# A change to a kernel

A Trainium2 kernel in raw Bass. Each change is traced through the code before it is run; then its result is given, and at the end why.

## The inputs

From the reference program:

~~~python
D_MODEL = 1024
BATCH = 1
SEQ = 2048
DEPTH = 1
DEC_BATCH = 8
DEC_SEQ = 16
PAST_LEN = 128
CHUNK = 64
D_MIX = D_MODEL
D_A = D_MIX // 2
D_B = D_MIX - D_A
N_GROUPS_A = 4
GROUP_DIM_A = D_A // N_GROUPS_A
GMLP_CHUNK = 128
N_HEADS_B = 8
HEAD_DIM_B = D_B // N_HEADS_B
LEFT_CHUNKS = 8
BAND = (LEFT_CHUNKS + 1) * CHUNK
MAX_REL = 128
N_REL = 2 * MAX_REL + 1
D_IN = 3 * D_A + 4 * D_B
ALPHA = (2 * DEPTH) ** 0.25
BETA = (8 * DEPTH) ** -0.25
LN_EPS = 1e-5
kernel_name = "hybrid_gmlp_bandattn_stream_step"
_drawn_inputs = setup_inputs
def setup_inputs(seed: int = 0) -> dict:
    key = jax.random.key(seed)
    ks = jax.random.split(key, 13)
    kv_past = min(LEFT_CHUNKS * CHUNK, PAST_LEN)
    def nrm(k, shape):
        return jax.random.normal(k, shape, jnp.float32)
    return {
        'x_prompt': nrm(ks[0], (BATCH, SEQ, D_MODEL)),
        'x_sample': nrm(ks[1], (DEC_BATCH, DEC_SEQ, D_MODEL)),
        'cache_k': nrm(ks[2], (DEPTH, DEC_BATCH, kv_past, N_HEADS_B, HEAD_DIM_B)),
        'cache_v': nrm(ks[3], (DEPTH, DEC_BATCH, kv_past, N_HEADS_B, HEAD_DIM_B)),
        'w_in': nrm(ks[4], (DEPTH, D_MODEL, D_IN)) * (D_MODEL ** -0.5),
        'w_sgu': nrm(ks[5], (DEPTH, N_GROUPS_A, GMLP_CHUNK, GMLP_CHUNK)) * (GMLP_CHUNK ** -0.5),
        'b_sgu': 1.0 + 0.1 * nrm(ks[6], (DEPTH, N_GROUPS_A, GMLP_CHUNK)),
        'ln_v_g': 1.0 + 0.1 * nrm(ks[7], (DEPTH, D_A)),
        'ln_v_b': 0.02 * nrm(ks[8], (DEPTH, D_A)),
        'rel_bias': 0.2 * nrm(ks[9], (DEPTH, N_HEADS_B, N_REL)),
        'w_out': nrm(ks[10], (DEPTH, D_MIX, D_MODEL)) * (D_MIX ** -0.5 * BETA),
        'ln_g': 1.0 + 0.1 * nrm(ks[11], (DEPTH, D_MODEL)),
        'ln_b': 0.02 * nrm(ks[12], (DEPTH, D_MODEL)),
    }
def setup_inputs(seed=0):
    import zlib
    import numpy as np
    out = dict(_drawn_inputs(seed))
    spreads = {}
    factors = {'b_sgu': 4.051, 'ln_v_b': 2.957, 'rel_bias': 8.0, 'ln_b': 2.906}
    for name, (base, spread) in spreads.items():
        noise = np.random.default_rng([zlib.crc32(name.encode()), seed]).standard_normal(out[name].shape)
        drawn = base * np.exp(spread * noise) if base else spread * noise
        out[name] = __import__('jax').numpy.asarray(drawn.astype(out[name].dtype))
    for name, factor in factors.items():
        out[name] = (out[name] * factor).astype(out[name].dtype)
    return out
~~~

## The kernel

This version passes the check below. Parts that the changes do not touch are left out, as marked.

~~~python
import numpy as np
import concourse.bass as bass
from concourse import mybir
from contextlib import ExitStack
P = 128
D = 1024
KC = D // P
SEQ = 2048
SB, SN = 8, 16
T = SEQ + SB * SN
TILES = T // P
PTILES = SEQ // P
GRP = 4
HD = 64
HEADS = 8
PAST = 128
SKEYS = PAST + SN
WIN = 640
CLIP = 128
REL = 6 * P
KEEP = 512
# ... lines 22 to 34 stand in the diff
GROUPS += [("z", 2), ("z", 3)] + [("v", g) for g in range(GRP)]
NGROUPS = len(GROUPS)
# ... lines 37 to 43 stand in the diff
SPLITS_IN.update({(23, 0): [24], (23, 1): [25], (23, 2): [26], (23, 3): [27]})
V_EARLY = 9
def projections():
    events = [("chunk", i, c) for c in range(NCH) for i in range(2)]
    events += [("va", t) for t in range(TILES)]
    events += [("chunk", i, c) for i in SINGLE for c in range(NCH)]
    return events + [("v", t) for t in range(TILES)]
EVENTS = projections()
DONE = {event: n + 1 for n, event in enumerate(EVENTS)}
def banks():
    place, used, chunk = {}, [0] * NCH, 0
    for event in EVENTS:
        if event[0] == "chunk":
            b, chunk = chunk % NCH, chunk + 1
        else:
            b = event[1] % 4 if event[0] == "va" else 1 + 2 * (event[1] % 2)
# ... lines 60 to 62 left out
BANK, BANK_USED = banks()
def stores():
    place, count, turn = {}, [0] * 4, 0
    for event in EVENTS:
# ... lines 67 to 70 left out
        elif event[0] == "va":
            slots = [2 + event[1] % 2] + ([0] if event[1] == TILES - 1 else [])
# ... lines 73 to 75 left out
        place[event] = [(s, count[s]) for s in slots]
        for s in slots:
            count[s] += 1
    return place, count
STAGED, STORES = stores()
OPENING_STORES = [len(range(s, 2 * NCH, 4)) for s in range(4)]
# ... lines 82 to 101 left out
UNITS = unit_order()
NU = len(UNITS)
PLACE = {(kind, a, b): u for u, (kind, a, b) in enumerate(UNITS)}
def heads_of(u):
    return 2 if UNITS[u][0] == "pair" else 1
def turned_groups(u):
    kind, t, _ = UNITS[u]
    return -(-2 * key_tiles(t) // 4) if kind == "pair" else 2
def before(count):
    out = [0]
    for u in range(NU):
        out.append(out[-1] + count(u))
    return out
HEADS_BEFORE = before(heads_of)
GROUPS_BEFORE = before(turned_groups)
STREAMS_BEFORE = before(lambda u: UNITS[u][0] == "stream")
TILES_BEFORE = before(lambda u: UNITS[u][0] == "pair" and UNITS[u][2] == GRP - 1)
def gate_step(tile):
    return PLACE["pair", tile, GRP - 1] + 2
V_STEPS = 2 * (TILES - V_EARLY)
STEPS = V_STEPS + 4 * TILES
ORDER = [*range(PTILES - 1), PTILES, PTILES - 1]
START = [V_STEPS + 4 * n for n in range(TILES)]
# ... lines 125 to 131 stand in the diff
        return [(0, 1, 0), (0, 3, P)]
    if t < 4:
        return [(0, t + 1, 0)]
    first = (t - 4) % KR
    n = min(5, KR - first)
    n = 3 if n == 5 else n
    return [(first, n, 512 - n * P), ((first + n) % KR, 5 - n, 512)]
def score_columns(t):
    return (key_runs(t)[0][2], 512 if t == 2 else key_tiles(t) * P)
def skewed(s_skew, heads, queries, past, keys):
# ... lines 142 to 144 left out
def hybrid_stream_step(nc, x, x_t, w_all, w_o, w_sgu, b_sgu, ln_v_g, ln_v_b, rel_rev, ln_g, ln_b,
# ... lines 146 to 150 left out
    with ctx:
        def dram(name, shape, dt=f32):
            return nc.dram_tensor(name, shape, dt).ap()
        def sem(name):
            return ctx.enter_context(nc.semaphore(name))
# ... lines 156 to 165 left out
        x_at = [2 * KC * 4 * t0 for t0, _ in CHUNKS]
        xh = [at(f"xh{c}", x_at[c], [KC, n], f32r) for c, (_, n) in enumerate(CHUNKS)]
        xl = [at(f"xl{c}", x_at[c] + 4 * KC * n, [KC, n], f32r) for c, (_, n) in enumerate(CHUNKS)]
        x_raw = [at(f"x_raw{c}", x_at[c] + 4 * KC * n, [KC, n]) for c, (_, n) in enumerate(CHUNKS)]
        ring_at = 2 * KC * 4 * T
        ring = at("ring", ring_at, [5, 2, KC, P], f32r)
        raw = [at(f"raw{s}", ring_at + 8192 * s + 4096, [KC, P]) for s in range(5)]
# ... lines 173 to 175 left out
        big_w, big_raw = at("big_w", u_at, [2, KC, P], f32r), at("big_raw", u_at + 4096, [KC, P])
# ... lines 177 to 200 left out
        low, den, rden = (at(name, x_at[1] + 32256 + 64 * j, [4]) for j, name in enumerate(("low", "den", "rden")))
# ... lines 202 to 204 left out
        v = [at(f"v{s}", a, [512]) for s, a in enumerate((mixb_at, mixb_at + 2048, wt_at, wt_at + 2048, u_at + 5120, kf_at))]
        wo_h = [at("wo_h0", x_at[2], [KC, 512], f32r), at("wo_h1", x_at[4], [KC, 512], f32r)]
        yr = [at(f"yr{s}", x_at[2] + 16384 + 4096 * s, [KC, P]) for s in range(2)]
        wo_l = [at("wo_l0", x_at[3], [KC, 512], f32r), at("wo_l1", ring_at, [KC, 512], f32r)]
        wo_raw = [at("wo_raw0", x_at[3], [KC, 512]), at("wo_raw1", ring_at, [KC, 512])]
        yh = [at(f"yh{s}", x_at[3 + s] + 16384, [KC, P], f32r) for s in range(2)]
        yl = [at(f"yl{s}", x_at[3 + s] + 20480, [KC, P], f32r) for s in range(2)]
# ... lines 212 to 221 left out
        s_ps = [ctx.enter_context(nc.psum_tensor(f"s_ps{h}", [P, 1024], f32)) for h in range(2)]
        pt_ps = [ctx.enter_context(nc.psum_tensor(f"pt_ps{e}", [P, 4, P], f32)) for e in range(2)]
        o_ps = ctx.enter_context(nc.psum_tensor("o_ps", [P, 512], f32))
        out_ps = ctx.enter_context(nc.psum_tensor("out_ps", [P, 512], f32))
        bank = [s_ps[0][:, 0:512], s_ps[0][:, 512:1024], s_ps[1][:, 0:512], s_ps[1][:, 512:1024],
                pt_ps[0][:].rearrange("p g t -> p (g t)")]
        mix_ps = [o_ps, out_ps]
        const_ready = sem("const_ready")
        zeroed = sem("zeroed")
        par_loaded = sem("par_loaded")
        blocks_loaded = sem("blocks_loaded")
        lnv_loaded = sem("lnv_loaded")
        bss_ready = sem("bss_ready")
        rel_loaded = sem("rel_loaded")
# ... lines 236 to 245 stand in the diff
        evac = [sem(f"evac{b}") for b in range(NCH)]
        handed = sem("handed")
        st_stored = [sem(f"st_stored{s}") for s in range(4)]
        mv_v_ready = sem("mv_v_ready")
        var_v_eps = sem("var_v_eps")
        rstd_v_ready = sem("rstd_v_ready")
        vn_centred = sem("vn_centred")
        vn_ready = sem("vn_ready")
        mix_done = sem("mix_done")
# ... lines 255 to 281 left out
        y_high = sem("y_high")
        y_split = sem("y_split")
# ... lines 284 to 291 left out
        r_ready = sem("r_ready")
        last_centred = sem("last_centred")
        last_ready = sem("last_ready")
# ... lines 295 to 299 left out
        qd_zero = sem("qd_zero")
        q_ready = sem("q_ready")
        so_kept = sem("so_kept")
        so_back = sem("so_back")
        ys_ready = sem("ys_ready")
        ys_stored = sem("ys_stored")
        def w_high(i):
            return big_w[:, 0] if SLOT[i] is None else ring[:, SLOT[i], 0]
        def w_low(i):
            return big_w[:, 1] if SLOT[i] is None else ring[:, SLOT[i], 1]
# ... lines 310 to 317 stand in the diff
            step = START[half // 2] + 2 * (half % 2)
            return s_ps[0][:, 0:512] if step > NU and half % 2 else out_ps[:]
        def out_free(half):
            step = START[half // 2] + 2 * (half % 2)
            return half - 1 if step > NU + 2 else half
# ... lines 323 to 329 stand in the diff
            def store_chunk(i, c):
                kind, g = GROUPS[i]
                event = ("chunk", i, c)
                t0, n = CHUNKS[c]
                m = min(n, SEQ - t0)
                b, used = BANK[event]
                slots = [s for s, _ in STAGED[event]]
                if kind == "z":
                    sp.wait_ge(evac[b], used + 1)
# ... lines 339 to 342 left out
                if kind in "qk":
                    dst = s_q if kind == "q" else s_k
                    sp.wait_ge(evac[b], used + 1)
                    for a, s in enumerate(slots):
                        sp.dma_start(dst[a, g, :, t0:t0 + m], st[s][:, 0:m]).then_inc(st_stored[s], 16)
                    if kind == "k" and c == NCH - 1:
                        sp.wait_ge(kf_full, 2 * g + 2)
                        sp.dma_start(k_tail[g, :, :], kf[:]).then_inc(kf_stored, 16)
            def load_mixb(m):
                g, c = divmod(m, NCH)
# ... lines 353 to 360 left out
            for c in range(NCH):
# ... lines 362 to 369 left out
            sp.wait_ge(proj_done, DONE["chunk", 1, NCH - 1])
# ... lines 371 to 376 left out
            for t in range(TILES):
                if t == TILES - 1:
                    sp.wait_ge(vn_ready, TILES)
                    sp.dma_start(gv_out, st[0][:]).then_inc(st_stored[0], 16)
                s = STAGED["va", t][0][0]
# ... lines 382 to 384 left out
            for t in (TILES - 2, TILES - 1):
                s, stored = STAGED["va", t][0]
# ... lines 387 to 389 left out
            for i in SINGLE:
                for c in range(NCH):
                    if GROUPS[i][0] == "u":
                        m = U_COUNT["chunk", i, c] - 1
                        sp.wait_ge(u_mixed, m + 1)
                        if m + 2 < GRP * NCH:
                            load_mixb(m + 2)
                    store_chunk(i, c)
            def store_v(t):
                (s, _), (b, used) = STAGED["v", t][0], BANK["v", t]
                sp.wait_ge(evac[b], used + 1)
                sp.dma_start(v_all[t * P:t * P + P, :], st[s][:]).then_inc(st_stored[s], 16)
            def load_qk(t):
                at_t = slice(t * P, t * P + P)
# ... lines 404 to 412 left out
            def load_y(n):
                tile = ORDER[n]
                if n >= 2:
                    sp.wait_ge(y_split, n - 1)
# ... lines 417 to 420 left out
                sp.dma_start(yr[n % 2][:], s_y[:, :, tile * P:tile * P + P].rearrange("k c t -> c k t")).then_inc(y_loaded[n % 2], 16)
            def load_x(n):
                if n >= 2:
                    sp.wait_ge(r_stored[n % 2], 16 * (n // 2))
                sp.dma_start(r[n % 2][:], x[ORDER[n] * P:ORDER[n] * P + P, :]).then_inc(r_loaded[n % 2], 16)
            def load_wo(j):
                h, k0 = j // 4, 2 * (j % 4)
                sp.dma_start(wo_raw[h][:, k0:k0 + 2, :], w_o[h, :, k0:k0 + 2, :]).then_inc(wo_loaded[j], 16)
# ... lines 429 to 433 left out
            for t in range(V_EARLY):
                store_v(t)
                if t == 3:
                    sp.wait_ge(proj_done, DONE["v", 3])
# ... lines 438 to 441 left out
                if t == 7:
                    sp.wait_ge(proj_done, DONE["v", 7])
                    sp.wait_ge(rel_stored, 16 * (2 + HEADS))
                    near = skewed(s_skew, slice(0, HEADS), P, WIN - P, WIN)[:, :, WIN - NEAR:WIN]
# ... lines 446 to 448 left out
                    sp.wait_ge(u_mixed, GRP * NCH)
                    load_v(0)
                    load_v(1)
            for step in range(STEPS + 4):
                unit = UNITS[step] if step < NU else None
                if unit is not None and unit[0] == "pair" and unit[2] == 0 and 1 <= unit[1] < PTILES - 1:
# ... lines 455 to 457 left out
                if earlier is not None and earlier[0] == "pair" and earlier[2] == 0 and 1 <= earlier[1] < PTILES - 1:
                    sp.wait_ge(weighed, step - 1)
                    if earlier[1] == 1:
                        sp.wait_ge(mix_done, TILES)
                    if earlier[1] == 3:
                        sp.wait_ge(ya_full, GRP * NCH)
# ... lines 464 to 467 left out
                if step <= V_STEPS and step >= 2 and step % 2 == 0:
                    store_v(V_EARLY + step // 2 - 1)
                for t in range(PTILES):
                    if GATED[t] == step:
                        sp.wait_ge(gated, t + 1)
                        sp.dma_start(s_y[GRP:2 * GRP, :, t * P:t * P + P].rearrange("g c t -> c g t"),
                                     st[t % 2][:].rearrange("p (g t) -> p g t", g=GRP)).then_inc(st_stored[t % 2], 16)
                if step == 10:
                    sp.wait_ge(proj_done, DONE["v", 13])
                    for j in range(4):
                        load_wo(j)
                if step == V_STEPS:
# ... lines 480 to 485 stand in the diff
                    load_values(0)
                    for h in range(HEADS):
                        src = skewed(s_skew, slice(h, h + 1), SN, PAST, SKEYS)[:, 0, :]
                        sp.dma_start(sbias[h * SN:(h + 1) * SN, :], src).then_inc(sbias_loaded, 16)
                    sp.dma_start(zs[:], s_z[:, :, SEQ:T].rearrange("g c t -> c g t")).then_inc(zs_loaded, 16)
                    sp.dma_start(gain[:], ln_g.partition_broadcast(P)).then_inc(ln_loaded, 16)
                    sp.dma_start(offset[:], ln_b.partition_broadcast(P)).then_inc(ln_loaded, 16)
                if earlier is not None and earlier[0] == "stream" and earlier[1] < SB - 1:
                    sp.wait_ge(scored, HEADS_BEFORE[step])
                    load_keys(earlier[1] + 1)
                if 2 <= step < NU + 2 and UNITS[step - 2][0] == "stream" and UNITS[step - 2][1] < SB - 1:
                    sp.wait_ge(weighed, step - 1)
                    load_values(UNITS[step - 2][1] + 1)
                if GATED[PTILES] == step:
                    sp.wait_ge(ys_ready, 2 * SB)
                    sp.dma_start(s_y[GRP:2 * GRP, :, SEQ:T].rearrange("g c t -> c g t"), ysb[:]).then_inc(ys_stored, 16)
# ... lines 502 to 519 stand in the diff
                sp.wait_ge(st_stored[s], 16 * (STORES[s] + PTILES // 2))
                sp.wait_ge(st_stored[2 + s], 16 * STORES[2 + s])
        @block.gpsimd
        def _(pool):
            nc.gpsimd.memset(minus_half[:], -0.5).then_inc(const_ready, 1)
            nc.gpsimd.memset(eps[:], EPS).then_inc(const_ready, 1)
            nc.gpsimd.memset(ident[:], 1.0).then_inc(const_ready, 1)
            nc.gpsimd.memset(wts[:], 0.0).then_inc(zeroed, 1)
            nc.gpsimd.memset(rel[:], 0.0).then_inc(rel_filled, 1)
            pool.wait_ge(const_ready, 3)
            nc.gpsimd.affine_select(out=ident[:], in_=ident[:], compare_op=ALU.is_equal, fill=0.0, base=0,
                                    pattern=[[-1, P]], channel_multiplier=1).then_inc(const_ready, 1)
            for m, held, need in ((wt, par_loaded, 16), (wts, blocks_loaded, 16 * SB)):
                pool.wait_ge(held, need)
                nc.gpsimd.affine_select(out=m[:], in_=m[:], compare_op=ALU.is_ge, fill=0.0, base=0,
                                        pattern=[[0, GRP], [1, P]], channel_multiplier=-1).then_inc(const_ready, 1)
            for t in range(TILES):
# ... lines 537 to 540 left out
            for i in SINGLE:
                for c, (t0, n) in enumerate(CHUNKS):
# ... lines 543 to 549 left out
            pool.wait_ge(proj_done, DONE["v", 7])
# ... lines 551 to 559 left out
            def split_wo(j):
                h, k0 = j // 4, 2 * (j % 4)
                held = (slice(None), slice(k0, k0 + 2), slice(None))
                pool.wait_ge(wo_loaded[j], 16)
                nc.gpsimd.tensor_copy(wo_h[h][held], wo_raw[h][held]).then_inc(wo_high, 1)
                pool.wait_ge(wo_high, j + 1)
                nc.gpsimd.tensor_tensor(wo_l[h][held], wo_raw[h][held], wo_h[h][held].bitcast(f32),
                                        ALU.subtract).then_inc(wo_done, 1)
            for j in range(4):
                split_wo(j)
            pool.wait_ge(proj_done, DONE["v", TILES - 1])
# ... lines 571 to 574 left out
            for n in range(TILES):
                pool.wait_ge(mv_ready, n + 1)
                nc.gpsimd.tensor_tensor(rstd[n % 2][:], mv[n % 2][:, 1:2], eps[:], ALU.add).then_inc(var_eps, 1)
                pool.wait_ge(var_eps, n + 1)
                nc.gpsimd.tensor_tensor(rstd[n % 2][:], rstd[n % 2][:], minus_half[:], ALU.pow).then_inc(rstd_ready, 1)
                if n < POOL_TILES:
                    pool.wait_ge(rstd_ready, n + 1)
                    nc.gpsimd.tensor_scalar(r[n % 2][:], r[n % 2][:], mv[n % 2][:, 0:1], rstd[n % 2][:],
                                            ALU.subtract, ALU.mult).then_inc(centred, 1)
                    pool.wait_ge(centred, n + 1)
                    nc.gpsimd.tensor_tensor(r[n % 2][:], r[n % 2][:], gain[:], ALU.mult).then_inc(scaled, 1)
                    pool.wait_ge(scaled, n + 1)
# ... lines 587 to 602 stand in the diff
                kind, g = GROUPS[i]
                event = ("chunk", i, c)
                t0, n = CHUNKS[c]
                (b, _), src = BANK[event], bank[BANK[event][0]][:, 0:n]
                act.wait_ge(proj_done, DONE[event])
                if kind == "u":
                    if g > 0:
                        act.wait_ge(ya_full, (g - 1) * NCH + c + 1)
                    elif c == 0:
                        act.wait_ge(vn_ready, TILES)
                    elif c == 2:
                        act.wait_ge(mixed, TILES)
# ... lines 615 to 623 left out
                if kind == "q" and c == NCH - 1:
                    nc.scalar.activation(qs[:, g, :], src[:, 256:384], ACT.Copy, scale=scale)
                if kind == "k" and c == NCH - 2:
                    if g:
                        act.wait_ge(kf_stored, 16 * g)
                    else:
                        act.wait_ge(rel_stored, 32)
                    nc.scalar.activation(kf[:, 0:256], src[:, 128:384], ACT.Copy).then_inc(kf_full, 1)
                if kind == "k" and c == NCH - 1:
                    nc.scalar.activation(ks[:, g, :], src[:, 256:384], ACT.Copy)
                    nc.scalar.activation(kf[:, 256:640], src, ACT.Copy).then_inc(kf_full, 1)
                nc.scalar.activation(st[s][:, 0:n].bitcast(f32r), src, ACT.Copy, scale=scale).then_inc(handed, 1)
            def copy_v(t):
                (s, stored), (b, _) = STAGED["v", t][0], BANK["v", t]
# ... lines 638 to 654 stand in the diff
                for i in range(2):
                    chunk(i, c)
            for t in range(TILES):
                b, _ = BANK["va", t]
                act.wait_ge(proj_done, DONE["va", t])
                if t == 0:
                    load_w(6)
                if t < 2:
                    act.wait_ge(st_stored[t], 16 * OPENING_STORES[t])
                else:
                    act.wait_ge(mix_done, t - 1)
                nc.scalar.activation(st[t % 2][:], bank[b], ACT.Gelu).then_inc(evac[b], 1)
                if t == 3:
                    high(6)
            for i in SINGLE:
                for c in range(NCH):
                    chunk(i, c)
                    if c == 0:
                        for n in LOADS_IN[i]:
                            load_w(n)
                    for n in SPLITS_IN.get((i, c), []):
                        high(n)
            for t in range(V_EARLY):
                copy_v(t)
            def copy_turned(unit, e):
                kind, t, _ = UNITS[unit]
                group = GROUPS_BEFORE[unit] + e
                act.wait_ge(turned, group + 1)
                if unit == 1 and e == 0:
                    act.wait_ge(ya_full, GRP * NCH)
                if kind == "stream":
                    rows = PAST if e == 0 else SN
                    nc.scalar.activation(pt[unit % 2][0:rows, e, :], pt_ps[group % 2][0:rows, 0, :], ACT.Copy).then_inc(pt_copied, 1)
                else:
                    m = min(4, 2 * key_tiles(t) - 4 * e)
                    nc.scalar.activation(pt[unit % 2][:, 4 * e:4 * e + m, :], pt_ps[group % 2][:, 0:m, :],
                                         ACT.Copy).then_inc(pt_copied, 1)
            def exponent(unit, h):
                kind, t, _ = UNITS[unit]
# ... lines 694 to 697 left out
                                     accum_out=den[:, s:s + 1]).then_inc(expd, 1)
            def y_high_part(n):
                if n >= 2:
                    act.wait_ge(out_done, 2 * n - 2)
                act.wait_ge(y_loaded[n % 2], 16 * (n // 2 + 1))
                nc.scalar.activation(yh[n % 2][:], yr[n % 2][:], ACT.Copy).then_inc(y_high, 1)
            for step in range(STEPS):
                if 2 <= step < NU + 2 and UNITS[step - 2][0] == "stream":
                    act.wait_ge(weighed, step - 1)
                    nc.scalar.activation(so[:], o_ps[:, 0:P], ACT.Copy).then_inc(so_kept, 1)
# ... lines 708 to 713 stand in the diff
                if groups > 2:
# ... lines 715 to 731 stand in the diff
            def chunk(i, c):
                kind, g = GROUPS[i]
                event = ("chunk", i, c)
                t0, n = CHUNKS[c]
                b, used = BANK[event]
                src = bank[b][:, 0:n]
                if kind == "u":
                    return
                s = STAGED[event][0][0]
                held = st[s][:, 0:n]
                dve.wait_ge(handed, HANDED[event])
                if kind in ("z", "za"):
                    nc.vector.scalar_tensor_tensor(out=held, in0=held, scalar=1.0, in1=src, op0=ALU.add,
                                                   op1=ALU.mult).then_inc(evac[b], 1)
                if kind == "za":
                    dve.wait_ge(evac[b], used + 1)
                    dve.wait_ge(u_mixed, ZA_COUNT[event])
                    nc.vector.scalar_tensor_tensor(out=held, in0=held, scalar=0.5, in1=u[:, t0:t0 + n],
                                                   op0=ALU.mult, op1=ALU.mult).then_inc(ya_full, 1)
                if kind in "qk":
                    s_low, stored = STAGED[event][1]
                    if stored:
                        dve.wait_ge(st_stored[s_low], 16 * stored)
# ... lines 755 to 767 stand in the diff
                for i in range(2):
                    chunk(i, c)
                if c == 1:
                    dve.wait_ge(rel_loaded, 16)
                    dve.wait_ge(rel_filled, 1)
                    nc.vector.tensor_copy(far[0:HEADS, :], kf[0:HEADS, 0:1]).then_inc(rel_shifted, 1)
                    dve.wait_ge(rel_shifted, 1)
                    nc.vector.tensor_scalar(kf[0:HEADS, 0:2 * CLIP + 1], kf[0:HEADS, 0:2 * CLIP + 1], far[0:HEADS, :], -1.0,
                                            ALU.subtract, ALU.mult).then_inc(rel_shifted, 1)
            dve.wait_ge(lnv_loaded, 48)
            for b in range(SB):
                nc.vector.tensor_copy(bss[:, :, b * SN:(b + 1) * SN], bs[:, :, 0:SN]).then_inc(bss_ready, 1)
            def mix_bias(t):
                s, stored = STAGED["va", t][0]
# ... lines 782 to 784 left out
                if t == TILES - 1:
# ... lines 786 to 790 left out
            for t in range(TILES):
                b, used = BANK["va", t]
                va = st[t % 2][:]
                dve.wait_ge(evac[b], used + 1)
                nc.vector.bn_stats(stats_v[:], va).then_inc(vn_centred, 1)
# ... lines 796 to 798 left out
                nc.vector.scalar_tensor_tensor(out=va, in0=va, scalar=mv_v[:, 0:1], in1=lnvg[:], op0=ALU.subtract,
# ... lines 800 to 804 left out
                nc.vector.scalar_tensor_tensor(out=va, in0=va, scalar=rstd_v[:], in1=lnvb[:], op0=ALU.mult,
                                               op1=ALU.add).then_inc(vn_ready, 1)
                if t == 3:
                    low_part(6)
            for i in SINGLE:
                for c in range(NCH):
                    if i == SINGLE[0] and c < 2:
                        mix_bias(TILES - 2 + c)
                    chunk(i, c)
                    for n in SPLITS_IN.get((i, c), []):
                        low_part(n)
            dve.wait_ge(far_ready, 3)
            dve.wait_ge(bias_ready, 1)
            def add_bias(unit, h):
                _, t, p = UNITS[unit]
# ... lines 820 to 822 left out
                if t >= 2:
                    first, block0 = (0, 0) if t >= 4 else ((384, 64) if t == 2 else (P, 64))
                    held = bias[:, first:first + n // 2]
                    b = bass.AP(held.tensor, held.offset, [held.ap[0], [near + block0 - first, 2], [1, n // 2]])
# ... lines 827 to 842 left out
            def normalise(unit, h):
                kind, t, _ = UNITS[unit]
                lo, n = (P if t == 2 else 0, score_columns(t)[1]) if kind == "pair" else (0, SKEYS)
                s, count = slot(unit, h), HEADS_BEFORE[unit] + h + 1
                dve.wait_ge(expd, count)
                nc.vector.reciprocal(rden[:, s:s + 1], den[:, s:s + 1]).then_inc(rden_ready, 1)
                dve.wait_ge(rden_ready, count)
# ... lines 850 to 858 left out
            def place_stream(b):
                at_b = slice(b * SN, b * SN + SN)
# ... lines 861 to 867 left out
            def gate_stream(b):
                at_b = slice(b * SN, b * SN + SN)
# ... lines 870 to 874 left out
                for h in range(2):
                    rows = slice(HD * h, HD * h + HD)
# ... lines 877 to 879 left out
            def residual(n, h):
                at_h = slice(512 * h, 512 * h + 512)
# ... lines 882 to 888 left out
            def moments(n):
                if n >= 2:
                    dve.wait_ge(rstd_ready, n - 1)
                    dve.wait_ge(centred, min(n - 1, POOL_TILES))
# ... lines 893 to 895 left out
            def finish(n):
                dve.wait_ge(ln_loaded, 32)
                dve.wait_ge(mv_ready, n + 1)
                nc.vector.scalar_tensor_tensor(out=r[n % 2][:], in0=r[n % 2][:], scalar=mv[n % 2][:, 0:1], in1=gain[:],
                                               op0=ALU.subtract, op1=ALU.mult).then_inc(last_centred, 1)
                dve.wait_ge(last_centred, n - POOL_TILES + 1)
                dve.wait_ge(rstd_ready, n + 1)
                for part in range(2):
                    at_d = slice(D // 2 * part, D // 2 * (part + 1))
                    nc.vector.scalar_tensor_tensor(out=r[n % 2][:, at_d], in0=r[n % 2][:, at_d], scalar=rstd[n % 2][:],
                                                   in1=offset[:, at_d], op0=ALU.mult, op1=ALU.add).then_inc(last_ready, 1)
            for step in range(STEPS):
                for t in range(PTILES):
                    if GATED[t] == step:
                        gate(t)
                if step < NU:
                    if UNITS[step][0] == "stream":
                        add_stream_bias(step)
                    else:
                        for h in range(2):
# ... lines 916 to 921 stand in the diff
                if step + 1 < NU and UNITS[step + 1][0] == "stream":
                    place_stream(UNITS[step + 1][1])
                if step >= V_STEPS and (step - V_STEPS) % 2 == 1:
                    n, h = divmod((step - V_STEPS) // 2, 2)
                    residual(n, h)
                    if h == 1:
# ... lines 928 to 938 stand in the diff
                event = ("chunk", i, c)
# ... lines 940 to 951 stand in the diff
                last.then_inc(proj_done, 1)
            def project_tile(kind, t, k0, k1):
                b, used = BANK[kind, t]
                c = max(n for n in range(NCH) if CHUNKS[n][0] <= t * P)
# ... lines 956 to 962 stand in the diff
                for kc in range(k0, k1):
                    for a, (xx, side) in enumerate(((xh[c], 0), (xh[c], 1), (xl[c], 0))):
                        last = nc.tensor.matmul(out, xx[:, kc, cols], ring[:, 0:GRP, side, kc, :],
                                                start=kc == 0 and a == 0, stop=kc == KC - 1 and a == 2)
                if k1 == KC:
                    last.then_inc(proj_done, 1)
            def mix(t):
                if t == 0:
                    pe.wait_ge(const_ready, 6)
                pe.wait_ge(vn_ready, t + 1)
                if t >= 2:
                    pe.wait_ge(mixed, t - 1)
                for g in range(GRP):
# ... lines 976 to 982 stand in the diff
                project_tile("va", t, 0, KC // 2)
                if t >= 2:
                    mix(t - 2)
                project_tile("va", t, KC // 2, KC)
            for i in SINGLE:
                for c in range(NCH):
                    project_chunk(i, c)
                    if i == SINGLE[0] and c < 2:
                        mix(TILES - 2 + c)
            for t in range(V_EARLY):
                project_tile("v", t, 0, KC)
            def scores(unit):
                _, t, p = UNITS[unit]
# ... lines 996 to 1006 left out
                for first, count, at_c in runs:
                    for i, (a, c) in enumerate(((0, 0), (0, 1), (1, 0))):
                        for h in range(2):
                            rows = slice(HD * h, HD * h + HD)
                            last = nc.tensor.matmul(s_ps[h][:, at_c:at_c + count * P], q[t % 2][rows, a * GRP + p, :],
                                                    k[rows, c * GRP + p, first * P:(first + count) * P],
                                                    start=i == 0, stop=i == 2)
                            if i == 2 and first == runs[-1][0] and at_c == runs[-1][2]:
                                last.then_inc(scored, 1)
            def stream_scores(unit):
# ... lines 1017 to 1020 left out
                for p in range(GRP):
                    last = nc.tensor.matmul(s_ps[0][2 * SN * p:2 * SN * (p + 1), 0:SKEYS], qd[:, p, :], kt[:, p, :],
                                            start=True, stop=True)
                last.then_inc(scored, 1)
            def turn(unit, e):
                kind, t, _ = UNITS[unit]
# ... lines 1027 to 1032 left out
                if kind == "stream":
                    held = prob[slot(unit, 0)][:, 0:PAST] if e == 0 else prob[slot(unit, 0)][:, PAST:SKEYS]
                    rows = PAST if e == 0 else SN
                    nc.tensor.transpose(pt_ps[group % 2][0:rows, 0, :], held, ident[:]).then_inc(turned, 1)
                    return
                lo = P if t == 2 else 0
                for i in range(4 * e, min(4 * e + 4, 2 * key_tiles(t))):
                    b, h = i // 2, i % 2
                    last = nc.tensor.transpose(pt_ps[group % 2][:, i - 4 * e, :],
                                               prob[slot(unit, h)][:, lo + b * P:lo + (b + 1) * P], ident[:])
                last.then_inc(turned, 1)
            def sums_free(unit):
                kind, t, p = UNITS[unit]
                if kind == "stream" or p == 0:
                    if TILES_BEFORE[unit]:
                        pe.wait_ge(gated, TILES_BEFORE[unit])
                    else:
                        pe.wait_ge(mixed, TILES)
                    if STREAMS_BEFORE[unit]:
                        pe.wait_ge(ys_ready, 2 * STREAMS_BEFORE[unit])
            def weigh(unit):
# ... lines 1054 to 1056 left out
                if kind == "stream":
                    pe.wait_ge(vs_loaded, 32 * (t + 1))
                    for src, vals in ((pt[unit % 2][:, 0, :], vc), (pt[unit % 2][0:SN, 1, :], vnew)):
                        n = PAST if vals is vc else SN
                        for g in range(GRP):
                            cols = slice(2 * SN * g, 2 * SN * (g + 1))
                            last = nc.tensor.matmul(o_ps[cols, 0:P], src[:, cols], vals[0:n, g * P:(g + 1) * P],
                                                    start=vals is vc, stop=vals is vnew, skip_group_check=True,
                                                    tile_position=(0, 2 * SN * g))
                    last.then_inc(weighed, 1)
# ... lines 1067 to 1070 left out
                for b in range(nk):
                    if b == 4:
                        pe.wait_ge(pt_copied, GROUPS_BEFORE[unit + 1])
                    for h in range(2):
                        last = nc.tensor.matmul(o_ps[64 * h:64 * h + 64, p * P:(p + 1) * P],
# ... lines 1076 to 1078 left out
                last.then_inc(weighed, 1)
# ... lines 1080 to 1082 left out
            def project_out(n, h, c0, c1):
                if h == 0 and c0 == 0:
                    pe.wait_ge(y_split, n + 1)
# ... lines 1086 to 1088 left out
                if c0 == 0:
                    if half:
                        pe.wait_ge(out_read, out_free(half))
                    else:
                        pe.wait_ge(mixed, TILES)
                for c in range(c0, c1):
                    for a, (y, w) in enumerate(((yh, wo_h), (yh, wo_l), (yl, wo_h))):
                        last = nc.tensor.matmul(out_bank(half), y[n % 2][:, c, :], w[h][:, c, :],
                                                start=c == 0 and a == 0, stop=c == KC - 1 and a == 2)
                if c1 == KC:
                    last.then_inc(out_done, 1)
            def quarter(step):
                if step < V_STEPS:
                    k0 = 4 * (step % 2)
                    project_tile("v", V_EARLY + step // 2, k0, k0 + 4)
                else:
                    n, j = divmod(step - V_STEPS, 4)
# ... lines 1106 to 1122 left out
def lay_out(x_prompt, x_sample, cache_k, cache_v, w_in, w_sgu, b_sgu, ln_v_g, ln_v_b, rel_bias, w_out, ln_g, ln_b):
# ... lines 1124 to 1126 left out
    base = {"u": 0, "va": 512, "za": 1024, "q": 1536, "k": 2048, "v": 2560, "z": 3072}
    groups = [w_in[:, base[kind] + g * P:base[kind] + g * P + P] for kind, g in GROUPS]
    w_all = np.stack([g.reshape(KC, P, P).transpose(1, 0, 2) for g in groups])
    return {
        "x": c(x),
        "x_t": c(x.T.reshape(KC, P, T).transpose(1, 0, 2)),
        "w_all": c(w_all),
        "w_o": c(w_out.reshape(KC, P, 2, 512).transpose(2, 1, 0, 3)),
# ... lines 1135 to 1161 left out
~~~

## The check

Each version is built for the chip and then run in the instruction-level simulator with its race detector on. The run must end, and the outputs must be finite and agree with the reference within bounds. A version can fail by a data race, a semaphore race, a deadlock, NaN or inf, wrong values, a read of memory that it has not written, or a refusal by the build. The simulator fills memory that was never written with NaN and refuses most reads of bytes that still belong to an earlier tile.

## Change 1, to the kernel above

~~~diff
--- before.py
+++ after.py
@@ -22,13 +22,14 @@
 NEAR = 320
 CHUNKS = [(0, 512), (512, 512), (1024, 384), (1408, 384), (1792, 384)]
 NCH = len(CHUNKS)
-PIECES = 4
+PIECES = [(0, k0, k0 + 1) for k0 in range(KC)] + [(c, k0, k0 + 2) for c in range(1, NCH) for k0 in range(0, KC, 2)]
+PIECES_OF = [[m for m, (c, _, _) in enumerate(PIECES) if c == n] for n in range(NCH)]
 ALPHA = 2.0 ** 0.25
 EPS = 1e-5
 QSCALE = -(HD ** -0.5)
 MASKED = 3.0e38
 KR = 6
-TAIL = 2
+TAIL = 3
 GROUPS = [("z", 0), ("z", 1)] + [("va", g) for g in range(GRP)]
 GROUPS += [(kind, g) for g in range(GRP) for kind in ("u", "za")]
 GROUPS += [(kind, g) for g in range(GRP) for kind in ("k", "q")]
@@ -37,7 +38,7 @@
 SINGLE = range(6, 24)
 V_FIRST = 24
 SLOT = [4, None, 0, 1, 2, 3, 4, 0, 1, 2, 3, 4, 0, 1, 2, 3, 4, 0, 1, 2, 0, 1, 3, 4, 0, 1, 2, 3]
-LOADED_BEFORE = [SLOT[:i].count(s) for i, s in enumerate(SLOT)]
+LOADED_BEFORE = [SLOT[2:i].count(s) for i, s in enumerate(SLOT)]
 LOADS_IN = {i: [i + 2] for i in SINGLE}
 LOADS_IN.update({6: [7, 8], 22: [24, 25, 26], 23: [27]})
 SPLITS_IN = {(i, 2): [i + 1] for i in SINGLE}
@@ -125,7 +126,7 @@
 SPLIT = [s - 1 for s in START]
 GATED = [gate_step(t) for t in range(PTILES)] + [PLACE["stream", SB - 1, None] + 3]
 Y_LOAD = [max(START[max(n - 2, 0)] + 1 - 7 * (n < 2), GATED[ORDER[n]] + 1) for n in range(TILES)]
-X_LOAD = [V_STEPS + 1, V_STEPS + 1] + [START[n - 2] + 7 for n in range(2, TILES)]
+X_LOAD = [V_STEPS, V_STEPS] + [START[n - 2] + 7 for n in range(2, TILES)]
 POOL_TILES = TILES - TAIL
 def key_runs(t):
     if t == 2:
@@ -236,10 +237,13 @@
         rel_filled = sem("rel_filled")
         rel_shifted = sem("rel_shifted")
         rel_stored = sem("rel_stored")
-        x_loaded = [sem(f"x_loaded{m}") for m in range(PIECES * NCH)]
+        x_loaded = [sem(f"x_loaded{m}") for m in range(len(PIECES))]
         xh_done = sem("xh_done")
         x_split = sem("x_split")
-        w_loaded = [sem(f"w_loaded{s}") for s in range(6)]
+        z_w_loaded = [[sem(f"z_w_loaded{i}{j}") for j in range(4)] for i in range(2)]
+        z_w_high = sem("z_w_high")
+        z_w_split = sem("z_w_split")
+        w_loaded = [sem(f"w_loaded{s}") for s in range(5)]
         wh_done = sem("wh_done")
         w_ready = sem("w_ready")
         proj_done = sem("proj_done")
@@ -310,8 +314,8 @@
         def w_raw(i):
             return big_raw[:] if SLOT[i] is None else raw[SLOT[i]][:]
         def piece(m):
-            c, k0 = m // PIECES, 2 * (m % PIECES)
-            return c, (slice(None), slice(k0, k0 + 2), slice(None))
+            c, k0, k1 = PIECES[m]
+            return c, (slice(None), slice(k0, k1), slice(None))
         def slot(unit, h):
             return (HEADS_BEFORE[unit] + h) % 4
         def out_bank(half):
@@ -323,7 +327,7 @@
         block = ctx.enter_context(nc.Block())
         @block.sync
         def _(sp):
-            for m in range(PIECES * NCH):
+            for m in range(len(PIECES)):
                 c, held = piece(m)
                 t0, n = CHUNKS[c]
                 sp.dma_start(x_raw[c][held], x_t[:, held[1], t0:t0 + n]).then_inc(x_loaded[m], 16)
@@ -480,6 +484,8 @@
                     sp.wait_ge(proj_done, DONE["v", TILES - 1])
                     for j in range(4, 8):
                         load_wo(j)
+                        if j % 2:
+                            load_x(j // 2 - 2)
                     load_keys(0)
                     sp.wait_ge(st_stored[3], 16 * STORES[3])
                     sp.wait_ge(st_stored[2], 16 * STORES[2])
@@ -502,18 +508,22 @@
                 for n in range(TILES):
                     if Y_LOAD[n] == step:
                         load_y(n)
-                    if START[n] + 6 == step and n < POOL_TILES:
-                        sp.wait_ge(r_ready, n + 1)
+                for n in range(TILES):
+                    if START[n] + 6 == step and n < TILES - 2:
+                        if n < POOL_TILES:
+                            sp.wait_ge(r_ready, n + 1)
+                        else:
+                            sp.wait_ge(last_ready, 2 * (n - POOL_TILES) + 2)
                         sp.dma_start(y_out[ORDER[n] * P:ORDER[n] * P + P, :], r[n % 2][:]).then_inc(r_stored[n % 2], 16)
-                    if X_LOAD[n] == step:
+                    if n >= 2 and X_LOAD[n] == step:
                         load_x(n)
-            for n in range(POOL_TILES, TILES):
+            for n in range(TILES - 2, TILES):
                 for part in range(2):
                     at_d = slice(D // 2 * part, D // 2 * (part + 1))
                     sp.wait_ge(last_ready, 2 * (n - POOL_TILES) + part + 1)
                     sp.dma_start(y_out[ORDER[n] * P:ORDER[n] * P + P, at_d], r[n % 2][:, at_d]).then_inc(r_stored[n % 2], 16)
             for s in range(2):
-                n_stores = sum(2 if n >= POOL_TILES else 1 for n in range(s, TILES, 2))
+                n_stores = sum(2 if n >= TILES - 2 else 1 for n in range(s, TILES, 2))
                 sp.wait_ge(r_stored[s], 16 * n_stores)
             sp.wait_ge(kf_stored, 16 * GRP)
             for s in range(2):
@@ -587,16 +597,21 @@
                     nc.gpsimd.tensor_tensor(r[n % 2][:], r[n % 2][:], offset[:], ALU.add).then_inc(r_ready, 1)
         @block.scalar
         def _(act):
+            def load_z_w(i, j):
+                k_j = slice(2 * j, 2 * j + 2)
+                act.dma_start(w_raw(i)[:, k_j, :], w_all[i, :, k_j, :]).then_inc(z_w_loaded[i][j], 16)
+            def z_high(i, j):
+                k_j = slice(2 * j, 2 * j + 2)
+                act.wait_ge(z_w_loaded[i][j], 16)
+                nc.scalar.activation(w_high(i)[:, k_j, :], w_raw(i)[:, k_j, :], ACT.Copy).then_inc(z_w_high, 1)
             def load_w(i):
-                s = 5 if SLOT[i] is None else SLOT[i]
-                act.dma_start(w_raw(i), w_all[i, :, :, :]).then_inc(w_loaded[s], 16)
+                act.dma_start(w_raw(i), w_all[i, :, :, :]).then_inc(w_loaded[SLOT[i]], 16)
             def high(i):
-                s = 5 if SLOT[i] is None else SLOT[i]
-                act.wait_ge(w_loaded[s], 16 * (LOADED_BEFORE[i] + 1))
+                act.wait_ge(w_loaded[SLOT[i]], 16 * LOADED_BEFORE[i] + 16)
                 nc.scalar.activation(w_high(i), w_raw(i), ACT.Copy).then_inc(wh_done, 1)
-            def x_high(c):
-                for m in range(PIECES * c, PIECES * (c + 1)):
-                    _, held = piece(m)
+            def x_high(pieces):
+                for m in pieces:
+                    c, held = piece(m)
                     act.wait_ge(x_loaded[m], 16)
                     nc.scalar.activation(xh[c][held], x_raw[c][held], ACT.Copy).then_inc(xh_done, 1)
             def chunk(i, c):
@@ -638,17 +653,22 @@
                 act.wait_ge(proj_done, DONE["v", t])
                 act.wait_ge(st_stored[s], 16 * stored)
                 nc.scalar.activation(st[s][:], bank[b], ACT.Copy).then_inc(evac[b], 1)
-            load_w(0)
-            load_w(1)
-            high(0)
-            x_high(0)
-            high(1)
-            x_high(1)
+            for j in range(2):
+                for i in range(2):
+                    load_z_w(i, j)
+            for j in range(4):
+                for i in range(2):
+                    z_high(i, j)
+                x_high(PIECES_OF[0][2 * j:2 * j + 2])
+                if j < 2:
+                    for i in range(2):
+                        load_z_w(i, j + 2)
+            x_high(PIECES_OF[1])
             for i in range(2, 6):
                 load_w(i)
             for c in range(NCH):
                 if c + 2 < NCH:
-                    x_high(c + 2)
+                    x_high(PIECES_OF[c + 2])
                 if c == NCH - 2:
                     for i in range(2, 6):
                         high(i)
@@ -708,6 +728,8 @@
                 groups = turned_groups(step - 1) if 1 <= step <= NU else 0
                 for e in range(min(2, groups)):
                     copy_turned(step - 1, e)
+                if step in SPLIT:
+                    y_high_part(SPLIT.index(step))
                 if step < NU:
                     for h in range(heads_of(step)):
                         exponent(step, h)
@@ -715,17 +737,20 @@
                     copy_turned(step - 1, 2)
                 if step < V_STEPS and step % 2 == 1:
                     copy_v(V_EARLY + step // 2)
-                if step in SPLIT:
-                    y_high_part(SPLIT.index(step))
         @block.vector
         def _(dve):
+            def z_low(i, j):
+                k_j = slice(2 * j, 2 * j + 2)
+                dve.wait_ge(z_w_high, 2 * j + i + 1)
+                nc.vector.tensor_tensor(w_low(i)[:, k_j, :], w_raw(i)[:, k_j, :], w_high(i)[:, k_j, :].bitcast(f32),
+                                        ALU.subtract).then_inc(z_w_split, 1)
             def low_part(i):
-                dve.wait_ge(wh_done, i + 1)
+                dve.wait_ge(wh_done, i - 1)
                 nc.vector.tensor_tensor(w_low(i), w_raw(i), w_high(i).bitcast(f32),
                                         ALU.subtract).then_inc(w_ready, 1)
-            def x_low(c):
-                for m in range(PIECES * c, PIECES * (c + 1)):
-                    _, held = piece(m)
+            def x_low(pieces):
+                for m in pieces:
+                    c, held = piece(m)
                     dve.wait_ge(xh_done, m + 1)
                     nc.vector.tensor_tensor(xl[c][held], x_raw[c][held], xh[c][held].bitcast(f32),
                                             ALU.subtract).then_inc(x_split, 1)
@@ -755,13 +780,14 @@
                     nc.vector.scalar_tensor_tensor(out=st[s_low][:, 0:n].bitcast(f32r), in0=src,
                                                    scalar=QSCALE if kind == "q" else 1.0, in1=held,
                                                    op0=ALU.mult, op1=ALU.subtract).then_inc(evac[b], 1)
-            low_part(0)
-            x_low(0)
-            low_part(1)
-            x_low(1)
+            for j in range(4):
+                for i in range(2):
+                    z_low(i, j)
+                x_low(PIECES_OF[0][2 * j:2 * j + 2])
+            x_low(PIECES_OF[1])
             for c in range(NCH):
                 if c + 2 < NCH:
-                    x_low(c + 2)
+                    x_low(PIECES_OF[c + 2])
                 if c == NCH - 2:
                     for i in range(2, 6):
                         low_part(i)
@@ -916,6 +942,11 @@
                             add_bias(step, h)
                 if 2 <= step < NU + 2 and UNITS[step - 2][0] == "stream":
                     gate_stream(UNITS[step - 2][1])
+                if step in SPLIT:
+                    n = SPLIT.index(step)
+                    dve.wait_ge(y_high, n + 1)
+                    nc.vector.tensor_tensor(yl[n % 2][:], yr[n % 2][:], yh[n % 2][:].bitcast(f32),
+                                            ALU.subtract).then_inc(y_split, 1)
                 if step < NU:
                     for h in range(heads_of(step)):
                         normalise(step, h)
@@ -928,11 +959,6 @@
                         moments(n)
                         if n >= POOL_TILES:
                             finish(n)
-                if step in SPLIT:
-                    n = SPLIT.index(step)
-                    dve.wait_ge(y_high, n + 1)
-                    nc.vector.tensor_tensor(yl[n % 2][:], yr[n % 2][:], yh[n % 2][:].bitcast(f32),
-                                            ALU.subtract).then_inc(y_split, 1)
         @block.tensor
         def _(pe):
             def project_chunk(i, c):
@@ -940,12 +966,12 @@
                 _, width = CHUNKS[c]
                 b, used = BANK[event]
                 if c == 0:
-                    pe.wait_ge(w_ready, i + 1)
+                    pe.wait_ge(w_ready, i - 1)
                 if used:
                     pe.wait_ge(evac[b], used)
                 for kc in range(KC):
                     if i == 0 and kc % 2 == 0:
-                        pe.wait_ge(x_split, PIECES * c + kc // 2 + 1)
+                        pe.wait_ge(x_split, PIECES_OF[c][kc // 2] + 1)
                     for a, (w, xx) in enumerate(((w_high(i), xh[c]), (w_high(i), xl[c]), (w_low(i), xh[c]))):
                         last = nc.tensor.matmul(bank[b][:, 0:width], w[:, kc, :], xx[:, kc, :],
                                                 start=kc == 0 and a == 0, stop=kc == KC - 1 and a == 2)
@@ -956,7 +982,7 @@
                 cols = slice(t * P - CHUNKS[c][0], t * P - CHUNKS[c][0] + P)
                 if k0 == 0:
                     if t == 0:
-                        pe.wait_ge(w_ready, 6 if kind == "va" else NGROUPS)
+                        pe.wait_ge(w_ready, (6 if kind == "va" else NGROUPS) - 2)
                     if used:
                         pe.wait_ge(evac[b], used)
                 out = bank[b].rearrange("p (g t) -> p g t", g=GRP)
@@ -976,7 +1002,17 @@
                     last = nc.tensor.matmul(mix_ps[t % 2][:, g * P:(g + 1) * P], st[t % 2][:, g * P:(g + 1) * P],
                                             (wt if t < PTILES else wts)[:, g, :], start=True, stop=True)
                 last.then_inc(mix_done, 1)
-            for c in range(NCH):
+            for kc in range(KC):
+                pe.wait_ge(x_split, PIECES_OF[0][kc] + 1)
+                for i in range(2):
+                    if kc % 2 == 0:
+                        pe.wait_ge(z_w_split, kc + i + 1)
+                    for a, (w, xx) in enumerate(((w_high(i), xh[0]), (w_high(i), xl[0]), (w_low(i), xh[0]))):
+                        last = nc.tensor.matmul(bank[i], w[:, kc, :], xx[:, kc, :],
+                                                start=kc == 0 and a == 0, stop=kc == KC - 1 and a == 2)
+                    if kc == KC - 1:
+                        last.then_inc(proj_done, 1)
+            for c in range(1, NCH):
                 for i in range(2):
                     project_chunk(i, c)
             for t in range(TILES):
~~~

### Trace

1. Hunks in order.
- Constants: `PIECES` becomes a list, `PIECES_OF` is new, `TAIL` goes 2 to 3, `LOADED_BEFORE` counts from group 2.
- `X_LOAD[0:2]` changes; `x_loaded` is resized; `z_w_loaded`, `z_w_high`, `z_w_split` are added; `w_loaded` drops to 5.
- `piece` and the x load loop follow the list.
- Sync: `load_x(0)`, `load_x(1)` move into the `V_STEPS` block; the tile 14 store in the step loop now waits `last_ready`; the tail bounds are written with `TILES - 2`.
- Scalar: quarter loads of groups 0 and 1, `z_high`, `x_high` over piece lists; `y_high_part` moves before `exponent`.
- Vector: `z_low`; `low_part` waits shift by 2; the `yl` split moves before `normalise`.
- Tensor: new kc-outer opening for chunk 0; `w_ready` and `x_split` thresholds change.

2. Pieces. Chunk 0 gives 8 single-kc pieces, m = 0..7; chunks 1 to 4 give four each, m = 8..23. `len(PIECES)` is 24, matching the 24 `x_loaded` semaphores, each used once. `x_high` runs over `PIECES_OF[0]` in pairs, then lists 1, 2, 3, 4, so `xh_done` reaches m+1 exactly after piece m. `x_low` takes the same order with `wait_ge(xh_done, m + 1)`. `xl` and `x_raw` share bytes (`x_at[c] + 4 * KC * n`), so the subtract is in place, and the high copy that reads the raw data is finished by that wait. PE waits for kc+1 in chunk 0; in chunk 1 at kc=2 it waits `PIECES_OF[1][1] + 1` = 10; in chunk 4 at kc=6 it waits 24. All three name the last needed piece.

3. Weights of groups 0 and 1. Does a quarter get read before it arrives? `load_z_w(i, j)` has its own semaphore, and `z_high` waits 16 on it. Loads j=0,1 are issued first; j=2 after the j=0 copies; j=3 after the j=1 copies, so each load is issued before its `z_high`. `z_w_high` after (i, j) is 2j+i+1, which `z_low` waits for. `z_w_split` follows the same order; PE at even kc waits `kc + i + 1`, which is 2j+i+1 with j = kc/2. At kc=6, i=1 it is 8, the total. Group 0 sits in ring slot 4, group 1 in `big_w`; both raw views are the low halves, again in place. Slices are [128,2,128] on both sides. The count closes.

4. Later groups. `high(2)` now brings `wh_done` to 1, and `low_part(2)` waits i-1 = 1. Group 6 is the sixteenth byte-load question: slot 4 used to have an earlier load by group 0; now `SLOT[2:6].count(4)` is 0, so it waits 16 on `w_loaded[4]`, which only group 6 has raised. Group 7, slot 0, waits 32 after groups 2 and 7. `load_w` never receives the `None` slot, as it is called from group 2 on. PE waits `w_ready` 4 for "va" (groups 2..5), 5 for group 6, and 26 for "v"; 26 low parts are made out of 28 groups. These agree.

5. Tensor opening. `BANK` puts ("chunk",0,0) in bank 0 and ("chunk",1,0) in bank 1. Can the interleaved groups clear each other's bits? Banks 0 and 1 are the two 512-column halves of `s_ps[0]`, two different 2 KiB banks. The Trainium skill's PSUM page limits a starting matmul's clear to its own bank, so each accumulation survives. `bank[i]` is 512 wide, as chunk 0. `proj_done` rises for i=0 then i=1 at kc=7, matching `DONE` 1 and 2. The rest starts at c=1, where `project_chunk` has no `w_ready` wait; groups 0 and 1 were fully waited for at c=0. No cycle: the scalar and vector openings need only DMAs and each other in matching order, and of the two only Scalar asks for `proj_done`, first in `chunk`.

6. Tail of 3. `POOL_TILES` is 14, so Vector finishes 14, 15, 16. Tiles 14 and 16 share `r[0]`, `mv[0]`, `rstd[0]`. For `r[0]`: `load_x(16)` waits `r_stored[0]` 128; stores 0,2,...,14 are eight singles, 128. The tile 14 store waits `last_ready` 2, at START[14]+6, before X_LOAD[16] = START[14]+7. Tiles 15 and 16 wait 3,4 and 5,6. Final stores: slot 0 has 8+2 = 10, slot 1 has 7+2 = 9, as `n_stores` computes.

7. Can Pool rewrite `rstd[0]` for tile 16 while `finish(14)` still reads it? Pool waits `mv_ready` 17. That comes from `moments(16)`, on data from `load_x(16)`, issued after `r_stored[0]` 128, hence after the store that waited `last_ready` 2. Although the waits inside `residual` are left out, tile 16's residual cannot use `r[0]` without `r_loaded`. `mv[0]`: the Vector read in `finish(14)` is closed by `last_centred` 1, the Pool read by `wait_ge(rstd_ready, n - 1)` = 15. `centred` at n=16 asks min(15,14) = 14, which Pool reaches with tiles 0..13. No deadlock there.

8. Moved y split. `V_STEPS` is 16 and SPLIT[n] = 15+4n. At step 15 `y_high_part(0)` now precedes `copy_v(16)`. Does `yh[0]` overwrite x that PE still reads? It lies in chunk 3, columns 1408..1791, last used by v tile 13. Scalar has already run `copy_v(15)` at step 13, with a `proj_done` wait for v 15, later in PE order. Safe. `yh[1]` lies in chunk 4 and is written at step 19, after `copy_v(16)`. `yl` follows `y_high`, and that followed `out_done` 2n-2, so tile n-2's matmuls are over.

9. Does the earlier position make a cycle? Scalar at step s waits `y_loaded` before `exponent(s)`. For n=0 the load is at max(10, GATED[0]+1), needing work of earlier steps. The `out_done` target comes from PE step s-4. Vector waits `y_high` before `normalise(s)`; Scalar before it needs only `turned` of unit s-1, fed by `normalise(s-1)`. `unit_order` is left out, so the exact GATED of late tiles is not visible; with NU = 72 a tile's gate is at most step 74 and loading 75, against SPLIT[15] = 75 and SPLIT[16] = 79. Even at equality the load asks for units before s, not `exponent(s)`.

10. Sync loop reorder. `load_y` for all n now goes before the stores of the step. It waits `y_split` n-1, made at step START[n-2]-1, which needs no store of that step. Stores fall at steps 2 mod 4, x loads at 3 mod 4, so those two keep their order.

11. `load_x(0)` and `load_x(1)`: j=5 gives 0, j=7 gives 1. They now come before the waits on `st_stored[3]` and `st_stored[2]`, but after `proj_done` for v 16. The address of `r` is left out. The visible map fills chunks 2, 3 and 4 with output-projection operands; whether `r` shares bytes with `st` or another late buffer cannot be settled. `X_LOAD[0:2]` is unused in the `n >= 2` branch, so there is no double load.

12. Weighing. All printed counts agree and no cycle appears. The riskiest access is the reuse of slot 0 by tiles 14 and 16, closed by `sp.wait_ge(last_ready, 2 * (n - POOL_TILES) + 2)` with the `r_stored` wait in `load_x`. The residual doubt is the unseen place of `r`, where a data race would arise. The forecast is a pass.

Verdict before the run: it passes the check (chance of passing: 82 in 100).

### Result

The version passed the check. It also gave the right result on a Trainium2 chip.

## Why change 1 passed

A near version deadlocked:

~~~text
DeadlockException: Deadlock detected!
simulate(): machine quiescent with 7 timeline(s) still parked — deadlock:
  Core 0: SP waits for an instruction of its own.
  Core 0: SP is stuck at I-858 (DMACopy, kernel.py:429): r_stored0 (Sem223) is 112 and must be >= 128. SP I-860 (DMACopy, kernel.py:521) would add 16, but comes 1 instruction after this wait, on the same engine; 3 more instructions would add to it.
  Core 0: PL is stuck at I-1212 (TensorTensor, kernel.py:584): mv_ready (Sem215) is 16 and must be >= 17. DVE I-4457 (BNStatsAggregate, kernel.py:918) would add 1, but comes 7 instructions after I-4445, where DVE is stuck.
[cut]
~~~

From that version to this one:

~~~diff
--- before.py
+++ after.py
@@ -510,10 +510,13 @@
                         load_y(n)
                 for n in range(TILES):
-                    if START[n] + 6 == step and n < POOL_TILES:
-                        sp.wait_ge(r_ready, n + 1)
+                    if START[n] + 6 == step and n < TILES - 2:
+                        if n < POOL_TILES:
+                            sp.wait_ge(r_ready, n + 1)
+                        else:
+                            sp.wait_ge(last_ready, 2 * (n - POOL_TILES) + 2)
                         sp.dma_start(y_out[ORDER[n] * P:ORDER[n] * P + P, :], r[n % 2][:]).then_inc(r_stored[n % 2], 16)
                     if n >= 2 and X_LOAD[n] == step:
                         load_x(n)
-            for n in range(POOL_TILES, TILES):
+            for n in range(TILES - 2, TILES):
                 for part in range(2):
                     at_d = slice(D // 2 * part, D // 2 * (part + 1))
@@ -521,5 +524,5 @@
                     sp.dma_start(y_out[ORDER[n] * P:ORDER[n] * P + P, at_d], r[n % 2][:, at_d]).then_inc(r_stored[n % 2], 16)
             for s in range(2):
-                n_stores = sum(2 if n >= POOL_TILES else 1 for n in range(s, TILES, 2))
+                n_stores = sum(2 if n >= TILES - 2 else 1 for n in range(s, TILES, 2))
                 sp.wait_ge(r_stored[s], 16 * n_stores)
             sp.wait_ge(kf_stored, 16 * GRP)
~~~

The riskiest place is slot 0 at the end. With `TAIL = 3`, `POOL_TILES` is 14, so tile 14 is finished by Vector, yet tile 16 still reuses `r[0]`. `load_x(16)` waits for `r_stored[0]` at 16 * 8 = 128, so all eight stores of tiles 0, 2, ..., 14 must be issued on the sync queue before it.

The branch `if START[n] + 6 == step and n < TILES - 2:` issues tile 14's store at step 78, after `sp.wait_ge(last_ready, 2 * (n - POOL_TILES) + 2)`, that is 2. `X_LOAD[16]` is step 79, so 128 can be reached.

The near version used `n < POOL_TILES` there and left tile 14 to `range(POOL_TILES, TILES)` after the loop. Only seven stores were issued in time: `r_stored0` stood at 112. SP I-858 waited for 128, while I-860, which would add 16, came later on the same engine; the three further adds fit the other half stores of tiles 14 and 16. Pool's wait for `mv_ready` 17 is then the missing tile 16.

The deciding rule comes from the code and the message: a wait cannot be met by an increment issued behind it on the same queue. The final counts follow: 10 and 9 stores.

The trace in hindsight. The forecast was right, and step 6 decided it: eight single stores make 128, with tile 14's store at step 78 before the load at step 79. Recounted, its `n_stores` of 10 and 9 hold.

Step 9 has one false word: "needs only `turned` of unit s-1". In a step whose unit s-2 is a stream, Scalar also runs `act.wait_ge(weighed, step - 1)`. That asks for unit s-2, so no cycle follows.

Step 9 also rests on the left-out `unit_order`, and step 7 on the left-out waits in `residual`. Step 11 left the address of `r` open. The simulator pass, with its race detector, settles that doubt for the simulator; the chip run gave the right result.

To carry over. When a change moves one more tile of a double-buffered loop into a separately stored tail, count the stores issued on the queue before each reload of that slot and compare them with the reload's wait.
